# A change to a kernel

A Trainium2 kernel in Tile. Each change is traced through the code before it is run; then its result is given, and at the end why.

## The inputs

From the reference program:

~~~python
D_MODEL = 1024
BATCH = 1
SEQ = 512
DEPTH = 2
N_A_LAYERS = DEPTH // 2
N_B_LAYERS = DEPTH - N_A_LAYERS
HG_EXPAND = 128
HG_HEADS = D_MODEL // HG_EXPAND
HG_DV = D_MODEL // HG_HEADS
HG_CHUNK = 32
ATT_HEAD_DIM = 64
ATT_Q_HEADS = D_MODEL // ATT_HEAD_DIM
ATT_KV_HEADS = 2
ATT_GROUP = ATT_Q_HEADS // ATT_KV_HEADS
WINDOW = 128
D_FF = 2816
CONV_WIDTH = 3
EPS = 1e-6
F32 = jnp.float32
GRID_W = 64
CTX_LEN = 256
N_MIXERS = 4
Q_BLOCK = 128
NORM_EPS = 1e-6
NEG_INF = -1e30
ROPE_BASE = 10000.0
ROPE_DIM = 64
MLA_HEADS = 8
MLA_Q_RANK = 384
MLA_KV_RANK = 256
MLA_NOPE = 128
MLA_ROPE = ROPE_DIM
MLA_V = 128
MLA_WIDTH = MLA_HEADS * MLA_V
HY_WIDTH = D_MODEL
HY_ORDER = 2
HY_SHORT = 3
HY_EMB = 33
HY_BANDS = (HY_EMB - 1) // 2
HY_FILT_HIDDEN = 64
HY_DECAY_TARGET = 1e-2
HY_FAST_DECAY = 0.3
HY_SLOW_DECAY = 1.5
SWA_Q_HEADS = 16
SWA_KV_HEADS = 4
SWA_GROUP = SWA_Q_HEADS // SWA_KV_HEADS
SWA_HEAD_DIM = ROPE_DIM
SWA_WINDOW = 128
SWA_WIDTH = SWA_Q_HEADS * SWA_HEAD_DIM
def setup_inputs(seed=0):
    out = dict(first_inputs(seed))
    for name, value in second_inputs(seed + 1).items():
        if name != "x":
            out[name + "_2"] = value
    return out
def setup_inputs(seed=0):
    import zlib
    import numpy as np
    out = dict(_drawn_inputs(seed))
    spreads = {}
    factors = {'hg_norm': 2.819,
     'hg_lb_logits': 6.912,
     'hg_out_norm': 4.362,
     'kv_norm': 8.0,
     'attn_norm': 8.0,
     'attn_sinks': 2.993,
     'ffn_norm': 3.039,
     'ffn_conv_b': 4.276,
     'final_norm': 2.858,
     'ctx_2': 7.584,
     'c_ctx_2': 3.128,
     'norm_g_2': 8.0,
     'ada_b_2': 7.149,
     'final_g_2': 2.801,
     'mla_q_norm_g_2': 8.0,
     'mla_kv_norm_g_2': 8.0,
     'mla_w_uq_2': 3.449,
     'hy_conv_b_2': 8.0,
     'hy_filt_freq_2': 8.0}
    for name, (base, spread) in spreads.items():
        noise = np.random.default_rng([zlib.crc32(name.encode()), seed]).standard_normal(out[name].shape)
        drawn = base * np.exp(spread * noise) if base else spread * noise
        out[name] = __import__('jax').numpy.asarray(drawn.astype(out[name].dtype))
    for name, factor in factors.items():
        out[name] = (out[name] * factor).astype(out[name].dtype)
    return out
~~~

## The kernel

This version passes the check below. Parts that the changes do not touch are left out, as marked.

~~~python
import math
from contextlib import ExitStack, contextmanager
import numpy as np
import concourse.bacc as bacc
import concourse.bass as bass
import concourse.tile as tile
from concourse import mybir
from concourse.bass_utils import run_bass_kernel_spmd
F32 = mybir.dt.float32
F32R = mybir.dt.float32r
I32 = mybir.dt.int32
U8 = mybir.dt.uint8
AF = mybir.ActivationFunctionType
ALU = mybir.AluOpType
AX = mybir.AxisListType
PSUM = bass.MemoryType.PSUM
P = 128
T = 512
D = 1024
KD = D // P
NT = T // P
EPS = 1e-6
DFF = 2816
NFF = DFF // P
HFF = NFF // 2
WU = 1024
class Vecs:
    def __init__(self):
        self.cols = []
        self.at = {}
        self.n = 0
    def add(self, name, v):
        v = np.asarray(v).reshape(-1)
        k = v.size // P
        self.at[name] = (self.n, k)
        self.cols.append(v.reshape(k, P).T)
        self.n += k
def w_feat(w):
    k, n = w.shape
    return np.ascontiguousarray(w.reshape(k // P, P, n // P, P).transpose(2, 1, 0, 3)).reshape(n // P, P, k)
def w_tok(w, cols, kper):
    k, n = w.shape
    a = w.reshape(k // P // kper, kper, P, n // cols, cols).transpose(3, 0, 2, 1, 4)
    return np.ascontiguousarray(a).reshape(n // cols, k // P // kper, P, kper * cols)
def x_feat(x):
    t, d = x.shape
    return np.ascontiguousarray(x.T.reshape(d // P, P, t).transpose(1, 0, 2))
def layout(inp):
    a = {}
    g = {k: np.asarray(v) for k, v in inp.items()}
    vec = Vecs()
    a["xT"] = x_feat(g["x"][0])
    w = g["hg_w_in"][0]
    a["hg_q"] = w_feat(w[:, :D])
    a["hg_f"] = w_feat(w[:, D : 2 * D])
    a["hg_i"] = w_tok(w[:, 2 * D : 3 * D], 512, 2)
    a["hg_g"] = w_tok(w[:, 3 * D :], 512, 2)
    a["hg_o"] = w_feat(g["hg_w_out"][0])
    vec.add("hg_norm", g["hg_norm"])
    vec.add("lb0", g["hg_lb_logits"][0])
    vec.add("lb1", g["hg_lb_logits"][1])
    vec.add("hg_on", g["hg_out_norm"])
    for l in range(2):
        up = g["ffn_w_up"][l]
        a[f"up{l}"] = np.stack([w_feat(up[:, :DFF]), w_feat(up[:, DFF:])], 1)
        dn = g["ffn_w_down"][l]
        a[f"dn{l}"] = np.stack([w_feat(dn[: DFF // 2]), w_feat(dn[DFF // 2 :])])
        vec.add(f"ffn_norm{l}", g["ffn_norm"][l])
        for j in range(3):
            vec.add(f"cw{l}{j}", g["ffn_conv_w"][l, j])
        vec.add(f"cb{l}", g["ffn_conv_b"][l])
    perm = np.concatenate([np.r_[64 * j : 64 * j + 64, 512 + 64 * j : 576 + 64 * j] for j in range(8)])
    a["wk"] = w_feat(g["w_kv"][:, :P])
    a["wv"] = w_feat(g["w_kv"][:, P:])
    a["wq"] = w_feat(g["attn_w_q"][0][:, perm])
    a["wo"] = w_feat(g["attn_w_o"][0][perm, :])
    vec.add("kv_norm", g["kv_norm"])
    vec.add("attn_norm", g["attn_norm"])
    a["sinks"] = np.ascontiguousarray(np.broadcast_to(g["attn_sinks"], (P, 16)))
    qi = np.arange(P)[:, None] + P
    dist = qi - np.arange(2 * P)[None, :]
    slopes = 2.0 ** (-8.0 * np.arange(1, 17) / 16)
    bias = np.where((dist >= 0) & (dist < 128), -8.0 * slopes[:, None, None] * dist, -1e30)
    a["alibi"] = np.ascontiguousarray(bias.transpose(1, 0, 2).astype(np.float32))
    aw = g["ada_w_2"].reshape(2, KD, P, 3, D)
    a["ada"] = np.ascontiguousarray(aw.transpose(0, 3, 1, 2, 4))
# ... lines 87 to 105 left out
    ukn = w_feat(uk[:, :, :P].reshape(256, 1024))
    ukv = w_tok(uk[:, :, P:].reshape(256, 1024), 256, 2)[:, 0]
    a["m_q"] = np.concatenate([uqn[0::2], uqn[1::2]], 2)
    a["m_k"] = np.concatenate([uqr, ukn[0::2], ukn[1::2]], 2)
# ... lines 110 to 112 left out
    inv = 10000.0 ** (-np.arange(n, dtype=np.float64) / n)
    tt = np.arange(T)
    ang = np.concatenate([(tt // 64)[:, None] * inv, (tt % 64)[:, None] * inv], 1)
    pi_ = np.arange(P)
    sgn = np.where(pi_ % 64 < 32, -1.0, 1.0)
# ... lines 118 to 131 left out
    feat = np.concatenate([tpos, np.cos(bands * wpos), -np.sin(bands * wpos)], 1)
    order = np.r_[0:T:2, 1:T:2]
    a["hf_x"] = np.ascontiguousarray(feat[order].T.astype(np.float32))
    a["hf_w0"] = g["hy_filt_w_in_2"][0]
    wh = g["hy_filt_w_hid_2"][0]
    a["hf_w1"] = wh[0]
    a["hf_w2"] = np.concatenate([wh[1], wh[1]], 1)
    fb = np.concatenate([g["hy_filt_b_2"][0], g["hy_filt_freq_2"][0]], 0).T
    a["hf_bf"] = np.concatenate([fb, fb], 0)
# ... lines 141 to 154 left out
    for b in (1, 2, 4, 8, 16, 32, 64):
        ms.append((s // (2 * b) == t // (2 * b)) & (s % (2 * b) < b) & (t % (2 * b) >= b))
    a["masks"] = np.ascontiguousarray(np.stack(ms, 1).astype(np.uint8)).view(np.int32)
    a["ident"] = np.eye(P, dtype=np.float32)
    return a, vec.at
def build(nc, tc, a, vat, out, ctx, stop=None):
    def pool(name, space=None):
        if space is None:
            return ctx.enter_context(tc.tile_pool(name=name, bufs=1))
        return ctx.enter_context(tc.tile_pool(name=name, bufs=1, space=space))
    cp = pool("const")
    sp = pool("sb")
    dp = ctx.enter_context(tc.tile_pool(name="dram", bufs=1, space=bass.MemoryType.DRAM))
    phase = [None, None, None]
    cnt = [0]
    BUFS = dict(xh=8, xl=8, raw=3, whi=3, wlo=3)
    def sb(tag, n=512, dt=F32, bufs=None):
        cnt[0] += 1
        if tag in ("t", "sq", "sqt", "rb"):
            b = phase[2][tag]
            if isinstance(b, tuple):
                tag, b = b
            return phase[0].tile([P, n], dt, name=f"{tag}_{cnt[0]}", tag=tag, bufs=b)
        return sp.tile([P, n], dt, name=f"{tag}_{cnt[0]}", tag=tag, bufs=bufs or BUFS[tag])
    def pt(tag, n=512, dt=F32, bufs=1):
        cnt[0] += 1
        return phase[0].tile([P, n], dt, name=f"{tag}_{cnt[0]}", tag=tag, bufs=bufs)
    def ppair(bufs):
        return pt("ph", 512, F32R, bufs), pt("pl", 512, F32R, bufs)
    @contextmanager
    def in_phase(name, **banks):
        with tc.tile_pool(name=name, bufs=1, reuse_waits="tile") as p_:
            with tc.tile_pool(name=name + "_ps", bufs=1, space=PSUM, reuse_waits="tile") as q_:
                phase[:] = p_, q_, dict(dict(t=6, sq=2, sqt=2, rb=1), **banks)
                yield
    fill = [None]
    @contextmanager
    def filler(name):
        with tc.tile_pool(name=name, bufs=1, reuse_waits="tile") as p_:
            fill[0] = p_
            yield
    def fl(tag, n=512, dt=F32, bufs=1):
        cnt[0] += 1
        return fill[0].tile([P, n], dt, name=f"{tag}_{cnt[0]}", tag=tag, bufs=bufs)
    def small(n=4):
        cnt[0] += 1
        return sp.tile([P, n], F32, name=f"sm_{cnt[0]}", tag=f"sm{n}", bufs=24)
    def ps(tag="acc", n=512):
        cnt[0] += 1
        return phase[1].tile([P, n], F32, name=f"{tag}_{cnt[0]}", tag=tag, bufs=phase[2][tag])
    def const(name, shape, dt=F32):
        t = cp.tile(shape, dt, name=name)
        nc.sync.dma_start(t, a[name])
        return t
    vec = const("vec", list(a["vec"].shape))
    def vcol(name, k=0):
        o, n = vat[name]
        return vec[:, o + k : o + k + 1]
    def vall(name):
        o, n = vat[name]
        return vec[:, o : o + n]
    h = []
    for k in range(KD):
        t_ = cp.tile([P, T], F32, name=f"h{k}")
        nc.scalar.dma_start(t_, a["xT"][:, k, :])
        h.append(t_)
    ones = cp.tile([P, P], F32, name="ones")
    nc.gpsimd.memset(ones, 1.0)
    def wload(src, n):
        raw = sb("raw", WU)
        nc.sync.dma_start(raw[:, :n], src)
        hi = sb("whi", WU, F32R)
        nc.scalar.copy(hi[:, :n], raw[:, :n])
        lo = sb("wlo", WU, F32R)
        nc.vector.tensor_sub(lo[:, :n], raw[:, :n], hi[:, :n].bitcast(F32))
        return hi, lo
    def mm3(dst, wh, wl, xh, xl, first, last):
        nc.tensor.matmul(dst, wh, xh, start=first, stop=False)
        nc.tensor.matmul(dst, wh, xl, start=False, stop=False)
        nc.tensor.matmul(dst, wl, xh, start=False, stop=last)
    def proj_feat(src, xs):
        ks = len(xs)
        acc = ps()
        parts = -(-ks * P // WU)
        per = -(-ks // parts)
        for k0 in range(0, ks, per):
            k1 = min(ks, k0 + per)
            wh, wl = wload(src[:, k0 * P : k1 * P], (k1 - k0) * P)
            for k in range(k0, k1):
                c = slice((k - k0) * P, (k - k0 + 1) * P)
                mm3(acc, wh[:, c], wl[:, c], xs[k][0], xs[k][1], k == 0, k == ks - 1)
        return acc
    def proj_tok(src, half):
        accs = [ps() for _ in range(NT)]
        for kk in range(KD // 2):
            wh, wl = wload(src[half, kk], 1024)
            for j in range(2):
                k = 2 * kk + j
                c = slice(j * 512, (j + 1) * 512)
                for t_ in range(NT):
                    s = slice(t_ * P, (t_ + 1) * P)
                    xh, xl = xs[k]
                    nc.tensor.matmul(accs[t_], xh[:, s], wh[:, c], start=k == 0, stop=False)
                    nc.tensor.matmul(accs[t_], xl[:, s], wh[:, c], start=False, stop=False)
                    nc.tensor.matmul(accs[t_], xh[:, s], wl[:, c], start=False, stop=k == KD - 1)
        return accs
    def split(src, scale=None, dst=None):
        hi, lo = dst or (sb("xh", 512, F32R), sb("xl", 512, F32R))
        if scale is None:
            nc.scalar.copy(hi, src)
            nc.vector.tensor_sub(lo, src, hi.bitcast(F32))
        else:
            nc.scalar.activation(hi, src, AF.Copy, scale=scale)
            nc.vector.scalar_tensor_tensor(lo, src, scale, hi.bitcast(F32), ALU.mult, ALU.subtract)
        return hi, lo
    def rsqrt(dst, x, n):
        y = small(n)
        nc.vector.tensor_scalar(y.bitcast(I32), x.bitcast(I32), 1, None, ALU.logical_shift_right)
        nc.vector.tensor_scalar(y.bitcast(I32), y.bitcast(I32), -1, 0x5F3759DF, ALU.mult, ALU.add)
        for i in range(3):
            u = small(n)
            nc.vector.scalar_tensor_tensor(u, y, -0.5, x, ALU.mult, ALU.mult)
            nc.vector.tensor_mul(u, u, y)
            o = dst if i == 2 else small(n)
            nc.vector.scalar_tensor_tensor(o, u, 1.5, y, ALU.add, ALU.mult)
            y = o
    def sumsq(tiles, scales=None, n=T, tag="sq"):
        acc = sb(tag)[:, :n]
        for k, t_ in enumerate(tiles):
            q = sb("sqt")[:, :n] if k else acc
            nc.scalar.activation(q, t_, AF.Square, scale=1.0 if scales is None else scales[k])
            if k:
                nc.vector.tensor_add(acc, acc, q)
        return acc
    def tok_sums(acc, nt=NT):
        s = ps("aux0")
        for c in range(nt):
            nc.tensor.matmul(s[:, c : c + 1], acc[:, c * P : (c + 1) * P], ones[:, 0:1], start=True, stop=True)
        return s
    def bcast(rt, nt=NT):
        b = ps("aux0")
        for c in range(nt):
            dg = sb("dg", P, bufs=4)
            nc.vector.tensor_scalar(dg, ident, rt[:, c : c + 1], None, ALU.mult)
            nc.tensor.matmul(b[:, c * P : (c + 1) * P], ones, dg, start=True, stop=True)
        r = sb("rb")
        nc.vector.tensor_copy(r[:, : nt * P], b[:, : nt * P])
        return r
    def transpose4(dst, srcs):
        for c, src in enumerate(srcs):
            nc.tensor.transpose(dst[:, c * P : (c + 1) * P], src, ident)
    def rms_rt(acc, n=D, nt=NT):
        s = tok_sums(acc, nt)
        v = small(nt)
        nc.vector.tensor_scalar(v, s[:, :nt], 1.0 / n, EPS, ALU.mult, ALU.add)
        rt = small(nt)
        rsqrt(rt, v, nt)
        return rt
    def rms_stats(tiles, n=D):
        rt = rms_rt(sumsq(tiles), n)
        return rt, bcast(rt)
    def add_h(n, acc):
        nc.vector.tensor_add(h[n], h[n], acc)
    def finish():
        for k in range(KD):
            nc.sync.dma_start(out[:, k, :], h[k])
    with in_phase("hgrn", acc=4, aux0=2, aux1=2):
        xs = [split(h[k], vcol("hg_norm", k)) for k in range(KD)]
        v0 = proj_tok(a["hg_i"], 0)
        ident = const("ident", [P, P])
        masks = const("masks", [P, 8, P // 4], I32).bitcast(U8)
        rt, rb = rms_stats(h)
        rts = small()
        nc.vector.tensor_scalar(rts, rt, 128.0**-0.5, None, ALU.mult)
        lb = cp.tile([P, 4, KD], F32, name="lb")
        l0, oml = lb[:, 0], lb[:, 1]
        e0, e1 = lb[:, 2], lb[:, 3]
        nc.vector.tensor_tensor(e0, vall("lb0"), vall("lb1"), ALU.subtract)
        nc.scalar.activation(l0, e0, AF.Sigmoid)
        nc.scalar.activation(oml, e0, AF.Sigmoid, scale=-1.0)
        v = [[None] * 2 for _ in range(NT)]
        for half in range(2):
            accs = proj_tok(a["hg_i"], half) if half else v0
            for t_ in range(NT):
                v[t_][half] = pt("ph", bufs=11)
                nc.vector.tensor_scalar(v[t_][half], accs[t_], rts[:, t_ : t_ + 1], None, ALU.mult)
        fg = []
        for n in range(KD):
            acc = proj_feat(a["hg_f"][n], xs)
            u = sb("t")
            nc.vector.tensor_mul(u, acc, rb)
            s = sb("t")
            nc.scalar.activation(s, u, AF.Sigmoid)
            f = pt("hT", bufs=8)
            nc.vector.tensor_scalar(f, s, oml[:, n : n + 1], l0[:, n : n + 1], ALU.mult, ALU.add)
            fg.append(f)
        sg = [[None] * 2 for _ in range(NT)]
        for half in range(2):
            accs = proj_tok(a["hg_g"], half)
            for t_ in range(NT):
                sg[t_][half] = pt("pl", bufs=11)
                nc.scalar.activation(sg[t_][half], accs[t_], AF.Silu, scale=rt[:, t_ : t_ + 1])
        SD = [pt(f"SD{i}").rearrange("p (c t) -> p c t", c=NT) for i in range(3)]
        for t_ in SD:
            nc.gpsimd.memset(t_, 0.0)
        zs = []
        for n in range(KD):
            acc = proj_feat(a["hg_q"][n], xs)
            u = sb("t")
            nc.vector.tensor_mul(u, acc, rb)
            Q = pt("hQ", bufs=3)
            nc.scalar.activation(Q, u, AF.Silu)
            Tt = fg[n]
            K = pt("hK", bufs=3)
            nc.vector.tensor_scalar(K, Tt, -1.0, 1.0, ALU.mult, ALU.add)
            S = SD[n % 3]
            So = pt("hS", 512, bufs=3)
            S1 = pt("hS1", 256, bufs=3)
            def diag(m):
                sc = ps(f"aux{n % 2}")
                for c in range(NT):
                    cs = slice(c * P, (c + 1) * P)
                    nc.tensor.matmul(sc[:, cs], K[:, cs], Q[:, cs], start=True, stop=True)
                nc.vector.copy_predicated(S, masks[:, m : m + 1, :].broadcast_to([P, NT, P]), sc.rearrange("p (c t) -> p c t", c=NT))
            diag(0)
            nc.vector.tensor_mul(Q, Q, Tt)
            b = 1
            m = 1
            while b < T:
                if b <= 64:
                    diag(m)
                    m += 1
                elif b == 128:
                    sc = ps(f"aux{n % 2}")
                    for j in range(2):
                        ks = slice(2 * j * P, (2 * j + 1) * P)
                        qs = slice((2 * j + 1) * P, (2 * j + 2) * P)
                        nc.tensor.matmul(sc[:, j * P : (j + 1) * P], K[:, ks], Q[:, qs], start=True, stop=True)
                    nc.scalar.copy(S1, sc[:, :256])
                else:
                    sc = ps(f"aux{n % 2}")
                    for j in range(2):
                        nc.tensor.matmul(sc[:, j * 256 : (j + 1) * 256], K[:, j * P : (j + 1) * P], Q[:, 256:], start=True, stop=True)
                    nc.scalar.copy(So, sc)
                nb = T // b
                if nb > 2:
                    tv = Tt.rearrange("p (n two b) -> p n two b", two=2, b=b)
                    qv = Q.rearrange("p (n two b) -> p n two b", two=2, b=b)
                    kv = K.rearrange("p (n two b) -> p n two b", two=2, b=b)
                    nc.vector.tensor_mul(qv[:, :, 1, :], qv[:, :, 1, :], tv[:, :, 0, 0:1].broadcast_to([P, nb // 2, b]))
                    nc.vector.tensor_mul(kv[:, :, 0, :], kv[:, :, 0, :], tv[:, :, 1, 0:1].broadcast_to([P, nb // 2, b]))
                    nc.vector.tensor_mul(tv[:, :, 0, 0], tv[:, :, 0, 0], tv[:, :, 1, 0])
                b *= 2
            o = ps(f"aux{n % 2}")
            half, cc = n // 4, slice((n % 4) * P, (n % 4 + 1) * P)
            for tt in range(NT):
                for sc_ in range(tt + 1):
                    if sc_ == tt:
                        blk = S[:, tt, :]
                    elif tt - sc_ == 1 and tt % 2 == 1:
                        blk = S1[:, (sc_ // 2) * P : (sc_ // 2 + 1) * P]
                    else:
                        o0 = sc_ * 256 + (tt - 2) * P
                        blk = So[:, o0 : o0 + P]
                    nc.tensor.matmul(o[:, tt * P : (tt + 1) * P], blk, v[sc_][half][:, cc], start=sc_ == 0, stop=sc_ == tt)
            ss = small()
            junk = pt(f"z{n % 2}", bufs=1)
            for tt in range(NT):
                nc.scalar.activation(junk[:, tt * P : (tt + 1) * P], o[:, tt * P : (tt + 1) * P], AF.Square, accum_out=ss[:, tt : tt + 1])
            vv = small()
            nc.vector.tensor_scalar(vv, ss, 1.0 / P, EPS, ALU.mult, ALU.add)
            ro = small()
            rsqrt(ro, vv, NT)
            z = pt(f"z{n % 2}", bufs=1)
            zt = ps(f"aux{n % 2}")
            for tt in range(NT):
                cs = slice(tt * P, (tt + 1) * P)
                nc.vector.scalar_tensor_tensor(z[:, cs], o[:, cs], ro[:, tt : tt + 1], sg[tt][half][:, cc], ALU.mult, ALU.mult)
                nc.tensor.transpose(zt[:, cs], z[:, cs], ident)
            zs.append(split(zt, vcol("hg_on"), ppair(11)))
        for n in range(KD):
            acc = proj_feat(a["hg_o"][n], zs)
            add_h(n, acc)
    if stop == "A":
        return finish()
    def ffn(l, filler=iter(())):
        rt, rb = rms_stats(h)
        xs = [split(h[k], vcol(f"ffn_norm{l}", k)) for k in range(KD)]
        for half in range(2):
            prods = []
            for j in range(HFF):
                n = half * HFF + j
                acc = proj_feat(a[f"up{l}"][n, 0], xs)
                g = sb("t")
                nc.vector.tensor_mul(g, acc, rb)
                c = sb("t")
                nc.scalar.activation(c, g, AF.Identity, bias=vcol(f"cb{l}", n), scale=vcol(f"cw{l}2", n))
                for d in (1, 2):
                    nc.vector.scalar_tensor_tensor(c[:, d:], g[:, : T - d], vcol(f"cw{l}{2 - d}", n), c[:, d:], ALU.mult, ALU.add)
                nc.scalar.activation(c, c, AF.Silu)
                nc.vector.tensor_mul(c, c, rb)
                acc = proj_feat(a[f"up{l}"][n, 1], xs)
                p = g
                nc.vector.tensor_mul(p, acc, c)
                prods.append(split(p, None, ppair(11)))
                next(filler, None)
                next(filler, None)
            for n in range(KD):
                acc = proj_feat(a[f"dn{l}"][half, n], prods)
                add_h(n, acc)
                next(filler, None)
        for _ in filler:
            pass
    def ada(l, third, vecs, res):
        accs = [fl("aacc", D, bufs=2) for _ in vecs]
        for k in range(KD):
            raw = fl("araw", D, bufs=2)
            nc.sync.dma_start(raw, a["ada"][l, third, k])
            for acc, v_ in zip(accs, vecs):
                if k == 0:
                    nc.vector.tensor_scalar(acc, raw, v_[:, k : k + 1], None, ALU.mult)
                else:
                    nc.vector.scalar_tensor_tensor(acc, raw, v_[:, k : k + 1], acc, ALU.mult, ALU.add)
            yield
        for acc in accs:
            sp_ = ps("aux0")
            for j in range(KD):
                nc.tensor.matmul(sp_[:, j : j + 1], acc[:, j * P : (j + 1) * P], ones[:, 0:1], start=True, stop=True)
            cnt[0] += 1
            o = cp.tile([P, KD], F32, name=f"ada_{cnt[0]}")
            nc.vector.tensor_add(o, sp_[:, :KD], vall(f"ada_b{l}")[:, third * KD : (third + 1) * KD])
            res.append(o)
    def gains(l, sc):
        cnt[0] += 1
        o = cp.tile([P, KD], F32, name=f"gain_{cnt[0]}")
        nc.vector.scalar_tensor_tensor(o, sc, 1.0, vall(f"norm_g{l}"), ALU.add, ALU.mult)
        return o
    def modulated(x, gain, rb, shift, n=T, dst=None):
        hi, lo = dst or (sb("xh", 512, F32R), sb("xl", 512, F32R))
        t_ = sb("t")[:, :n]
        nc.vector.scalar_tensor_tensor(t_, x, gain, rb[:, :n], ALU.mult, ALU.mult)
        nc.scalar.activation(hi[:, :n], t_, AF.Identity, bias=shift)
        nc.vector.scalar_tensor_tensor(lo[:, :n], t_, shift, hi[:, :n].bitcast(F32), ALU.add, ALU.subtract)
        return hi, lo
    mods = {}
    def ada_all():
        sv = [cp.tile([P, KD], F32, name=f"silu_c{i}") for i in range(2)]
        nc.scalar.activation(sv[0], vall("c"), AF.Silu)
        nc.scalar.activation(sv[1], vall("cc"), AF.Silu)
        for l in range(2):
            for third in range(3):
                mods[l, third] = []
                yield from ada(l, third, sv if l == 0 and third < 2 else sv[:1], mods[l, third])
    with in_phase("ffn0", acc=6, aux0=2), filler("ada"):
        ffn(0, ada_all())
    (shift, shift_c), (scale, scale_c), (gate_y,) = (mods[0, i] for i in range(3))
    (shift1,), (scale1,), (gate1,) = (mods[1, i] for i in range(3))
    if stop == "B":
        return finish()
    with in_phase("swa", acc=4, aux0=2, aux1=2):
        rt, rb = rms_stats(h)
        big = [pt(f"big{i}", KD * T, F32R).rearrange("p (j t) -> p j t", j=KD) for i in range(2)]
        xkv = [split(h[k], vcol("kv_norm", k), (big[0][:, k], big[1][:, k])) for k in range(KD)]
# ... lines 518 to 521 left out
        acc = proj_feat(a["wk"][0], xkv)
        kT = pt("kT")
        nc.vector.tensor_mul(kT, acc, rb)
        acc = proj_feat(a["wv"][0], xkv)
        vT = sb("t")
        nc.vector.tensor_mul(vT, acc, rb)
        vps = ps("aux1")
        transpose4(vps, [vT[:, c * P : (c + 1) * P] for c in range(NT)])
        vtok = pt("vtok")
        nc.scalar.copy(vtok, vps)
        xs = [split(h[k], vcol("attn_norm", k)) for k in range(KD)]
        oh, ol = [pt(f"big{i}", KD * T, F32R).rearrange("p (j t) -> p j t", j=KD) for i in range(2)]
        for G in range(2):
            qT = []
            for j in range(4 * G, 4 * G + 4):
                acc = proj_feat(a["wq"][j], xs)
                q = pt("qT", bufs=6)
                nc.vector.tensor_mul(q, acc, rb)
                qT.append(q)
            for c in range(NT):
                cq = slice(c * P, (c + 1) * P)
                ns = 1 if c == 0 else 2
                w = ns * P
                s0 = (c + 1) * P - w
                opv = ps("aux1")
                for kv in range(2):
                    r = slice(64 * kv, 64 * kv + 64)
                    m = small()
                    e = []
                    for pr in range(2):
                        sc = ps("aux0")
                        for i in range(2):
                            j = 2 * pr + i
                            hd = 8 * kv + 4 * G + j
                            sl = slice(i * 256, i * 256 + w)
                            nc.tensor.matmul(sc[:, sl], qT[j][r, cq], kT[r, s0 : s0 + w], start=True, stop=True)
                            et = pt("e", 256, bufs=8)
                            nc.vector.tensor_tensor_reduce(et[:, :w], sc[:, sl], alibi[:, hd, 256 - w :], 0.125, sinks[:, hd : hd + 1], ALU.add, ALU.max, m[:, j : j + 1])
                            e.append(et)
                    h0 = 8 * kv + 4 * G
                    nm = small()
                    nc.vector.tensor_scalar(nm, m, -1.0, None, ALU.mult)
# ... lines 564 to 568 left out
                    for j in range(4):
                        nc.scalar.activation(e[j][:, :w], e[j][:, :w], AF.Exp, bias=nm[:, j : j + 1], accum_out=den[:, j : j + 1])
                    rd = small()
                    nc.vector.tensor_add(den, den, es)
# ... lines 573 to 575 left out
                    for b in range(ns):
                        tp = ps("aux1")
                        transpose4(tp, [e[j][:, b * P : (b + 1) * P] for j in range(4)])
                        pT = pt("pT", bufs=4)
                        nc.scalar.copy(pT, tp)
                        st = s0 // P + b
                        nc.tensor.matmul(opv[r, :], vtok[:, st * P + 64 * kv : st * P + 64 * kv + 64], pT, start=b == 0, stop=b == ns - 1)
                o_h, o_l = oh[:, 4 * G : 4 * G + 4, cq], ol[:, 4 * G : 4 * G + 4, cq]
                ov = opv.rearrange("p (j t) -> p j t", j=4)
                nc.scalar.copy(o_h, ov)
                nc.vector.tensor_sub(o_l, ov, o_h.bitcast(F32))
        os_ = [(oh[:, j, :], ol[:, j, :]) for j in range(KD)]
# ... lines 588 to 592 left out
    spec = dp.tile([2, 4, 2, P, 1024], F32, name="spec")
    def dft_tables(which, get):
        res = []
        for i in which:
            raw = sb("raw", WU)
            nc.sync.dma_start(raw[:, :512], a["dft"][i])
            th, tl = get("th", 512, F32R, len(which)), get("tl", 512, F32R, len(which))
            split(raw[:, :512], None, (th, tl))
            res.append([x.rearrange("p (t f) -> p t f", t=2) for x in (th, tl)])
        return res
    def dft(o, tab, xh, xl):
        th, tl = tab
        for ft in range(2):
            fs = slice(ft * P, (ft + 1) * P)
            for t_ in range(2):
                mm3(o[:, ft * 256 : ft * 256 + 256], th[:, t_, fs], tl[:, t_, fs], xh[:, t_], xl[:, t_], t_ == 0, t_ == 1)
    def filters():
        tabs = dft_tables((0, 1, 2, 3), fl)
        x = fl("fko", 1024, bufs=2)[:, :512]
        nc.sync.dma_start(x[:33, :], a["hf_x"])
        ws = []
        for i in range(3):
            w_ = fl(f"hw{i}", P if i == 2 else 64)
            nc.sync.dma_start(w_[: 33 if i == 0 else 64, :], a[f"hf_w{i}"])
            ws.append(w_)
        bf = fl("hbf", 6)
        nc.sync.dma_start(bf, a["hf_bf"])
        fbs = fl("hfbs", 3)
        nc.vector.tensor_mul(fbs, bf[:, 3:6], bf[:, 0:3])
        MAGIC = 12582912.0
        C1 = 6.28125
        C2 = float(np.float32(2 * math.pi - C1))
        C3 = float(2 * math.pi - C1 - float(np.float32(2 * math.pi - C1)))
        yield
        for i in range(3):
            kk, m = (33 if i == 0 else 64), (P if i == 2 else 64)
            o = ps("aux0")
            nc.tensor.matmul(o[:m, :], ws[i][:kk, :m], x[:kk, :], start=True, stop=True)
            arg, n_ = fl("fh", 1024)[:, :512], fl("fo", 1024)[:, :512]
            ar, nr = arg[:m, :], n_[:m, :]
# ... lines 633 to 639 left out
            nc.scalar.activation(x[:m, :], ar, AF.Sin)
            yield
        hd, hh = fl("hd", 512, F32R), fl("fob", 512, F32R)
        nc.scalar.copy(hd[:64, :], x[:64, :])
        nc.scalar.copy(hh[64:, :], x[64:, :])
        nc.vector.tensor_sub(hd[64:, :], x[64:, :], hh[64:, :].bitcast(F32))
        for ch in range(4):
            dec = fl("dec", 1024)
            nc.sync.dma_start(dec, a["hf_dec"][ch])
            for o_ in range(2):
                wr = fl("hwo", 512)
                nc.sync.dma_start(wr, a["hf_wo"][o_, ch])
                for pm in range(2):
                    w_ = fl("hwc", 256)
                    nc.vector.tensor_tensor(w_, wr[:, :256], wr[:, 256:], ALU.subtract if pm else ALU.add)
                    w2h, w2l = fl("hwh", 256, F32R), fl("hwl", 256, F32R)
                    split(w_, None, (w2h, w2l))
                    fh, fo = fl("fh", 1024, F32R), fl("fo", 1024, F32R)
                    for hf in range(2):
                        o = ps("aux1")
                        for t_ in range(2):
                            ts_ = slice((2 * hf + t_) * P, (2 * hf + t_ + 1) * P)
                            os = o[:, t_ * 256 : t_ * 256 + 256]
                            nc.tensor.matmul(os, hd[:, ts_], w2h, start=True, stop=False)
                            nc.tensor.matmul(os, hd[:, ts_], w2l, start=False, stop=True)
                        hs = slice(hf * 512, hf * 512 + 512)
                        v_ = fl("fv", 512)
                        nc.vector.tensor_mul(v_, o, dec[:, hs])
                        split(v_, None, (fh[:, hs], fo[:, hs]))
                    f4, o4 = (x_.rearrange("p (e t c) -> p e t c", e=2, t=2) for x_ in (fh, fo))
                    pe_, po_ = ps("aux0"), ps("aux0")
                    dft(pe_, tabs[2 * pm], f4[:, 0], o4[:, 0])
                    dft(po_, tabs[2 * pm + 1], f4[:, 1], o4[:, 1])
                    ob = fl("fob", 512)
                    nc.scalar.copy(ob, po_)
                    ko = fl("fko", 1024, bufs=2)
                    nc.vector.tensor_add(ko[:, :512], pe_, ob)
                    if pm:
                        nc.vector.tensor_tensor(ko[:, 512:], ob, pe_, ALU.subtract)
                    else:
                        nc.vector.tensor_tensor(ko[:, 512:], pe_, ob, ALU.subtract)
                    nc.sync.dma_start(spec[o_, ch, pm], ko)
                    yield
    with in_phase("ffn1", acc=4, aux0=2, aux1=2, t=5), filler("filt"):
        ffn(1, filters())
    if stop == "D":
        return finish()
    with in_phase("mla", rb=2, acc=2, aux0=1, sc=2, tp=1):
        A = gains(0, scale)
        Ac = gains(0, scale_c)
        AF_ = cp.tile([P, KD], F32, name="AF_")
        nc.vector.tensor_mul(AF_, A, vall("final_norm"))
        NC = 256
        NK = T + NC
        ctx_ = []
        for k in range(0, KD, 2):
            t_ = sb("t")
            nc.sync.dma_start(t_.rearrange("p (k t) -> p k t", k=2), a["ctxT"][:, k : k + 2])
            ctx_ += [t_[:, :NC], t_[:, NC:]]
# ... lines 699 to 702 left out
        for k in range(KD):
            o0 = (k % 2) * NC
            dst = cb[k // 2][:, o0 : o0 + NC], cb[4 + k // 2][:, o0 : o0 + NC]
            xc.append(modulated(ctx_[k], Ac[:, k : k + 1], rbc, shift_c[:, k : k + 1], NC, dst))
        s1 = sumsq(h)
        s2 = sumsq(h, [vcol("final_norm", k) for k in range(KD)])
# ... lines 709 to 711 left out
        nc.vector.tensor_mul(m2, r1, r1)
        nc.vector.tensor_mul(m2, m2, sp2[:, :NT])
        nc.vector.tensor_scalar(m2, m2, 1.0 / D, EPS, ALU.mult, ALU.add)
        r2 = small()
# ... lines 716 to 719 left out
        xs = [modulated(h[k], AF_[:, k : k + 1], rb12, shift[:, k : k + 1]) for k in range(KD)]
# ... lines 721 to 723 left out
        nc.sync.dma_start(rope, a["rope"])
        def two(src):
            wh, wl = wload(src, D)
            oc, ox = ps(), ps()
            for o, xx, n in ((oc, xc, NC), (ox, xs, T)):
                for k in range(KD):
                    cs = slice(k * P, (k + 1) * P)
                    mm3(o[:, :n], wh[:, cs], wl[:, cs], xx[k][0][:, :n], xx[k][1][:, :n], k == 0, k == KD - 1)
            return oc, ox
        lat, sq = [], [None, None]
# ... lines 734 to 748 left out
        def swapped(o):
            x_ = sb("t")
            for qd in range(4):
                nc.scalar.copy(x_[32 * qd : 32 * qd + 32, :], o[32 * (qd ^ 1) : 32 * (qd ^ 1) + 32, :])
            return x_
        def roped(dst, o, ct, st):
            x_ = swapped(o)
            nc.vector.tensor_mul(dst, o, ct)
            nc.vector.tensor_mul(x_, x_, st)
            nc.vector.tensor_add(dst, dst, x_)
# ... lines 759 to 776 left out
        for n in range(KD):
# ... lines 778 to 781 left out
            if n == 1:
# ... lines 783 to 786 left out
                nc.vector.tensor_mul(sinq, rope[:, 1], rbq)
        def mmk(o, wh, wl, w0, xx, cols):
            for k in range(len(xx)):
                cs = slice(w0 + k * P, w0 + (k + 1) * P)
                mm3(o, wh[:, cs], wl[:, cs], xx[k][0][:, cols], xx[k][1][:, cols], k == 0, k == len(xx) - 1)
# ... lines 792 to 829 left out
        SCALE = 192.0**-0.5
        zs = []
# ... lines 832 to 836 left out
                o = ps("aux0")
                for c in range(NT):
                    cs = slice(c * P, (c + 1) * P)
                    sc = ps("sc", 1024)
# ... lines 841 to 874 left out
    with in_phase("hyena", acc=2, aux0=1, tr=1, f=3, inv=1, sq=("ob", 1), sqt=("pmv", 1), t=2):
        A1 = gains(1, scale1)
        rt, rb = rms_stats(h)
        xs = [modulated(h[k], A1[:, k : k + 1], rb, shift1[:, k : k + 1]) for k in range(KD)]
        tabs = dft_tables((0, 1, 2, 3, 4, 5), pt)
        inv_tabs = [tabs[4], tabs[5], tabs[1], tabs[3]]
        def conv_proj(n):
            acc = proj_feat(a["hy_in"][n], xs)
            c = pt("x", bufs=6)
            nc.scalar.activation(c, acc, AF.Identity, bias=vcol("hb", n), scale=vcol("hw1", n))
            nc.vector.scalar_tensor_tensor(c[:, 1:], acc[:, : T - 1], vcol("hw0", n), c[:, 1:], ALU.mult, ALU.add)
            nc.vector.scalar_tensor_tensor(c[:, : T - 1], acc[:, 1:], vcol("hw2", n), c[:, : T - 1], ALU.mult, ALU.add)
            return c
        def long_conv(o_, ch, z):
# ... lines 889 to 899 left out
            Z = []
# ... lines 901 to 972 left out
        rt, rb = rms_stats(h)
# ... lines 974 to 976 left out
def trace(nc, a, vat, out, stop=None):
    with tile.TileContext(nc) as tc:
        with ExitStack() as ctx:
            build(nc, tc, a, vat, out, ctx, stop)
def kernel(**inputs):
    arrays, vat = layout(inputs)
    nc = bacc.Bacc("TRN2", target_bir_lowering=False, num_devices=1)
    aps = {}
    for name, v in arrays.items():
        aps[name] = nc.dram_tensor(f"in_{name}", v.shape, mybir.dt.from_np(v.dtype), kind="ExternalInput").ap()
    out = nc.dram_tensor("out_y", (P, KD, T), F32, kind="ExternalOutput").ap()
    trace(nc, aps, vat, out)
    r = run_bass_kernel_spmd(nc, [{f"in_{n}": v for n, v in arrays.items()}], core_ids=[0])
    y = np.asarray(r.results[0]["out_y"])
    return np.ascontiguousarray(y.transpose(2, 1, 0)).reshape(1, T, D)
~~~

## The check

Each version is built for the chip and then run in the instruction-level simulator with its race detector on. The run must end, and the outputs must be finite and agree with the reference within bounds. A version can fail by a data race, a semaphore race, a deadlock, NaN or inf, wrong values, a read of memory that it has not written, or a refusal by the build. The simulator fills memory that was never written with NaN and refuses most reads of bytes that still belong to an earlier tile. Tile gives a tile its slot at its first write; tiles of one tag take their slots in the order in which the code first writes them, while other ready work may be reordered; a deadlock over slots is found when the kernel is built. The race detector takes semaphore waits and drains, with what follows from them, as order. Queue order serves between TensorE's matmuls and transposes, except in the row-tile case below; on another engine it does not order a compute instruction's write after an earlier compute instruction's read, whatever the distance. It also counts as data races, when nothing orders them, two engines on one PSUM bank and 32-partition quadrant, reads included; two matmuls from different row tiles of one tiling mode into one bank and quadrant; and two Pool instructions in which different Q7 cores both read or both write the same 16 partitions, the cores being counted from each operand's start partition. A wait on an engine's compute instruction covers its earlier compute instructions. Most reads of SBUF or PSUM bytes last written under another tensor's name are refused, padding included.

## Change 1, to the kernel above

~~~diff
--- before.py
+++ after.py
@@ -53,8 +53,10 @@
     w = g["hg_w_in"][0]
     a["hg_q"] = w_feat(w[:, :D])
     a["hg_f"] = w_feat(w[:, D : 2 * D])
-    a["hg_i"] = w_tok(w[:, 2 * D : 3 * D], 512, 2)
-    a["hg_g"] = w_tok(w[:, 3 * D :], 512, 2)
+    a["hg_i0"] = w_tok(w[:, 2 * D : 2 * D + 512], 512, 2)
+    a["hg_g0"] = w_tok(w[:, 3 * D : 3 * D + 512], 512, 2)
+    a["hg_i1"] = w_tok(w[:, 2 * D + 512 : 3 * D], 256, 4)
+    a["hg_g1"] = w_tok(w[:, 3 * D + 512 :], 256, 4)
     a["hg_o"] = w_feat(g["hg_w_out"][0])
     vec.add("hg_norm", g["hg_norm"])
     vec.add("lb0", g["hg_lb_logits"][0])
@@ -244,10 +246,24 @@
                 c = slice((k - k0) * P, (k - k0 + 1) * P)
                 mm3(acc, wh[:, c], wl[:, c], xs[k][0], xs[k][1], k == 0, k == ks - 1)
         return acc
-    def proj_tok(src, half):
-        accs = [ps() for _ in range(NT)]
+    def proj_tok_q(src, xs):
+        for qt in range(2):
+            ws = [wload(src[qt, i], 1024) for i in range(2)]
+            for t_ in range(NT):
+                s = slice(t_ * P, (t_ + 1) * P)
+                acc = ps()
+                for k in range(KD):
+                    wh, wl = ws[k // 4]
+                    c = slice((k % 4) * 256, (k % 4 + 1) * 256)
+                    xh, xl = xs[k]
+                    nc.tensor.matmul(acc[:, :256], xh[:, s], wh[:, c], start=k == 0, stop=False)
+                    nc.tensor.matmul(acc[:, :256], xl[:, s], wh[:, c], start=False, stop=False)
+                    nc.tensor.matmul(acc[:, :256], xh[:, s], wl[:, c], start=False, stop=k == KD - 1)
+                yield qt, t_, acc[:, :256]
+    def proj_tok(src, xs, tags):
+        accs = [ps(tg) for tg in tags]
         for kk in range(KD // 2):
-            wh, wl = wload(src[half, kk], 1024)
+            wh, wl = wload(src[0, kk], 1024)
             for j in range(2):
                 k = 2 * kk + j
                 c = slice(j * 512, (j + 1) * 512)
@@ -318,9 +334,11 @@
     def finish():
         for k in range(KD):
             nc.sync.dma_start(out[:, k, :], h[k])
-    with in_phase("hgrn", acc=4, aux0=2, aux1=2):
+    with in_phase("hgrn", acc=2, aux0=2, aux1=2, aux2=2, sq=1):
         xs = [split(h[k], vcol("hg_norm", k)) for k in range(KD)]
-        v0 = proj_tok(a["hg_i"], 0)
+        TOKA = ("aux1", "aux1", "aux2", "aux2")
+        TOKB = ("aux0", "aux0", "aux1", "aux1")
+        v0 = proj_tok(a["hg_i0"], xs, TOKA)
         ident = const("ident", [P, P])
         masks = const("masks", [P, 8, P // 4], I32).bitcast(U8)
         rt, rb = rms_stats(h)
@@ -333,66 +351,83 @@
         nc.scalar.activation(l0, e0, AF.Sigmoid)
         nc.scalar.activation(oml, e0, AF.Sigmoid, scale=-1.0)
         v = [[None] * 2 for _ in range(NT)]
-        for half in range(2):
-            accs = proj_tok(a["hg_i"], half) if half else v0
+        def values(accs):
             for t_ in range(NT):
-                v[t_][half] = pt("ph", bufs=11)
-                nc.vector.tensor_scalar(v[t_][half], accs[t_], rts[:, t_ : t_ + 1], None, ALU.mult)
+                v[t_][0] = pt("ph", bufs=11)
+                nc.scalar.activation(v[t_][0], accs[t_], AF.Copy, scale=rts[:, t_ : t_ + 1])
+        sg = [[None] * 2 for _ in range(NT)]
+        def gates(accs):
+            for t_ in range(NT):
+                sg[t_][0] = pt("pl", bufs=11)
+                nc.scalar.activation(sg[t_][0], accs[t_], AF.Silu, scale=rt[:, t_ : t_ + 1])
+        def second_half(dst, src, tag, func, r_):
+            for qt, t_, acc in proj_tok_q(src, xs):
+                if qt == 0:
+                    dst[t_][1] = pt(tag, bufs=11)
+                nc.scalar.activation(dst[t_][1][:, qt * 256 : qt * 256 + 256], acc, func, scale=r_[:, t_ : t_ + 1])
+        values(v0)
         fg = []
         for n in range(KD):
             acc = proj_feat(a["hg_f"][n], xs)
             u = sb("t")
             nc.vector.tensor_mul(u, acc, rb)
-            s = sb("t")
-            nc.scalar.activation(s, u, AF.Sigmoid)
+            nc.scalar.activation(u, u, AF.Sigmoid)
             f = pt("hT", bufs=8)
-            nc.vector.tensor_scalar(f, s, oml[:, n : n + 1], l0[:, n : n + 1], ALU.mult, ALU.add)
+            nc.vector.tensor_scalar(f, u, oml[:, n : n + 1], l0[:, n : n + 1], ALU.mult, ALU.add)
             fg.append(f)
-        sg = [[None] * 2 for _ in range(NT)]
-        for half in range(2):
-            accs = proj_tok(a["hg_g"], half)
-            for t_ in range(NT):
-                sg[t_][half] = pt("pl", bufs=11)
-                nc.scalar.activation(sg[t_][half], accs[t_], AF.Silu, scale=rt[:, t_ : t_ + 1])
-        SD = [pt(f"SD{i}").rearrange("p (c t) -> p c t", c=NT) for i in range(3)]
-        for t_ in SD:
-            nc.gpsimd.memset(t_, 0.0)
-        zs = []
-        for n in range(KD):
+        gates(proj_tok(a["hg_g0"], xs, TOKB))
+        def queries(n):
             acc = proj_feat(a["hg_q"][n], xs)
             u = sb("t")
             nc.vector.tensor_mul(u, acc, rb)
             Q = pt("hQ", bufs=3)
             nc.scalar.activation(Q, u, AF.Silu)
+            return Q
+        SD = [pt(f"SD{i}").rearrange("p (c t) -> p c t", c=NT) for i in range(3)]
+        for t_ in SD:
+            nc.gpsimd.memset(t_, 0.0)
+        zs = []
+        Qs = {0: queries(0), 1: queries(1)}
+        for n in range(KD):
+            if n + 2 < KD:
+                Qs[n + 2] = queries(n + 2)
+            aux = f"aux{n % 3}"
+            Q = Qs.pop(n)
             Tt = fg[n]
             K = pt("hK", bufs=3)
-            nc.vector.tensor_scalar(K, Tt, -1.0, 1.0, ALU.mult, ALU.add)
+            nc.scalar.activation(K, Tt, AF.Identity, bias=ones[:, 0:1], scale=-1.0)
             S = SD[n % 3]
             So = pt("hS", 512, bufs=3)
             S1 = pt("hS1", 256, bufs=3)
-            def diag(m):
-                sc = ps(f"aux{n % 2}")
+            def diag():
+                sc = ps(aux)
                 for c in range(NT):
                     cs = slice(c * P, (c + 1) * P)
                     nc.tensor.matmul(sc[:, cs], K[:, cs], Q[:, cs], start=True, stop=True)
-                nc.vector.copy_predicated(S, masks[:, m : m + 1, :].broadcast_to([P, NT, P]), sc.rearrange("p (c t) -> p c t", c=NT))
-            diag(0)
+                return sc.rearrange("p (c t) -> p c t", c=NT)
+            def masked(m):
+                nc.vector.copy_predicated(S, masks[:, m : m + 1, :].broadcast_to([P, NT, P]), diag())
+            masked(0)
             nc.vector.tensor_mul(Q, Q, Tt)
             b = 1
             m = 1
             while b < T:
-                if b <= 64:
-                    diag(m)
+                if b <= 16:
+                    masked(m)
                     m += 1
+                elif b <= 64:
+                    sc = diag()
+                    for r0 in range(0, P, 2 * b):
+                        nc.scalar.copy(S[r0 : r0 + b, :, r0 + b : r0 + 2 * b], sc[r0 : r0 + b, :, r0 + b : r0 + 2 * b])
                 elif b == 128:
-                    sc = ps(f"aux{n % 2}")
+                    sc = ps(aux)
                     for j in range(2):
                         ks = slice(2 * j * P, (2 * j + 1) * P)
                         qs = slice((2 * j + 1) * P, (2 * j + 2) * P)
                         nc.tensor.matmul(sc[:, j * P : (j + 1) * P], K[:, ks], Q[:, qs], start=True, stop=True)
                     nc.scalar.copy(S1, sc[:, :256])
                 else:
-                    sc = ps(f"aux{n % 2}")
+                    sc = ps(aux)
                     for j in range(2):
                         nc.tensor.matmul(sc[:, j * 256 : (j + 1) * 256], K[:, j * P : (j + 1) * P], Q[:, 256:], start=True, stop=True)
                     nc.scalar.copy(So, sc)
@@ -401,11 +436,15 @@
                     tv = Tt.rearrange("p (n two b) -> p n two b", two=2, b=b)
                     qv = Q.rearrange("p (n two b) -> p n two b", two=2, b=b)
                     kv = K.rearrange("p (n two b) -> p n two b", two=2, b=b)
-                    nc.vector.tensor_mul(qv[:, :, 1, :], qv[:, :, 1, :], tv[:, :, 0, 0:1].broadcast_to([P, nb // 2, b]))
-                    nc.vector.tensor_mul(kv[:, :, 0, :], kv[:, :, 0, :], tv[:, :, 1, 0:1].broadcast_to([P, nb // 2, b]))
-                    nc.vector.tensor_mul(tv[:, :, 0, 0], tv[:, :, 0, 0], tv[:, :, 1, 0])
+                    if b == 128:
+                        nc.vector.tensor_scalar(qv[:, 1, 1, :], qv[:, 1, 1, :], tv[:, 1, 0, 0:1], None, ALU.mult)
+                        nc.vector.tensor_scalar(kv[:, 0, 0, :], kv[:, 0, 0, :], tv[:, 0, 1, 0:1], None, ALU.mult)
+                    else:
+                        nc.vector.tensor_mul(qv[:, :, 1, :], qv[:, :, 1, :], tv[:, :, 0, 0:1].broadcast_to([P, nb // 2, b]))
+                        nc.vector.tensor_mul(kv[:, :, 0, :], kv[:, :, 0, :], tv[:, :, 1, 0:1].broadcast_to([P, nb // 2, b]))
+                        nc.vector.tensor_mul(tv[:, :, 0, 0], tv[:, :, 0, 0], tv[:, :, 1, 0])
                 b *= 2
-            o = ps(f"aux{n % 2}")
+            o = ps(aux)
             half, cc = n // 4, slice((n % 4) * P, (n % 4 + 1) * P)
             for tt in range(NT):
                 for sc_ in range(tt + 1):
@@ -418,20 +457,24 @@
                         blk = So[:, o0 : o0 + P]
                     nc.tensor.matmul(o[:, tt * P : (tt + 1) * P], blk, v[sc_][half][:, cc], start=sc_ == 0, stop=sc_ == tt)
             ss = small()
-            junk = pt(f"z{n % 2}", bufs=1)
+            z = pt(f"z{n % 3}")
             for tt in range(NT):
-                nc.scalar.activation(junk[:, tt * P : (tt + 1) * P], o[:, tt * P : (tt + 1) * P], AF.Square, accum_out=ss[:, tt : tt + 1])
+                nc.scalar.activation(z[:, tt * P : (tt + 1) * P], o[:, tt * P : (tt + 1) * P], AF.Square, accum_out=ss[:, tt : tt + 1])
             vv = small()
             nc.vector.tensor_scalar(vv, ss, 1.0 / P, EPS, ALU.mult, ALU.add)
             ro = small()
             rsqrt(ro, vv, NT)
-            z = pt(f"z{n % 2}", bufs=1)
-            zt = ps(f"aux{n % 2}")
+            z = pt(f"z{n % 3}")
+            zt = ps(aux)
             for tt in range(NT):
                 cs = slice(tt * P, (tt + 1) * P)
                 nc.vector.scalar_tensor_tensor(z[:, cs], o[:, cs], ro[:, tt : tt + 1], sg[tt][half][:, cc], ALU.mult, ALU.mult)
                 nc.tensor.transpose(zt[:, cs], z[:, cs], ident)
             zs.append(split(zt, vcol("hg_on"), ppair(11)))
+            if n == 1:
+                second_half(v, a["hg_i1"], "ph", AF.Copy, rts)
+            if n == 2:
+                second_half(sg, a["hg_g1"], "pl", AF.Silu, rt)
         for n in range(KD):
             acc = proj_feat(a["hg_o"][n], zs)
             add_h(n, acc)
~~~

### Trace

1. The diff in order.
 - Layout: `hg_i` and `hg_g` become `hg_i0`, `hg_g0` (512 columns, kper 2) and `hg_i1`, `hg_g1` (256 columns, kper 4).
 - `proj_tok_q` is new and uses tag `acc`; `proj_tok` now takes `xs` and PSUM tags.
 - Phase banks become acc=2 and aux0, aux1, aux2 at 2 each, with SBUF `sq` at 1.
 - Values and gates move to ScalarE. Their second halves run after heads 1 and 2, with tags `ph`, `pl`.
 - The sigmoid runs in place. `queries` runs two heads ahead on `hQ`.
 - K is made on ScalarE. For b = 32 and 64, rectangle copies replace the masks.
 - At b == 128 only two blocks are scaled. The z tags become three, and the heads rotate over three aux tags.

2. Weight shapes. `w_tok(w[:, 2 * D + 512 : 3 * D], 256, 4)` has k=1024, n=512, so it gives (2, 2, 128, 1024). `src[qt, i]` holds k tiles 4i to 4i+3, each 256 columns wide, and `ws[k // 4]` with `(k % 4) * 256` addresses them: k=0 takes 0:256 of load 0, k=5 takes 256:512 of load 1, k=7 takes 768:1024. `hg_i0` is (1, 4, 128, 1024) and is read as `src[0, kk]` for kk 0 to 3. The indices fit.

3. PSUM banks. 2+2+2+2 = 8, each tile one 2 KiB bank. The first `proj_tok` holds aux1 twice and aux2 twice; `rms_stats` then needs only aux0, one tile for sums and one for the broadcast. The values need `rts`, which comes from the aux0 sums, so no cycle forms. TOKB later takes aux0 twice, free after `rb` is copied and `v` computed, and aux1 twice, free after `values(v0)`. A head holds `o` and `zt` together in its aux tag, which is two slots; every `sc` is consumed before `zt`.

4. `acc=2` in `proj_tok_q`: each acc is one accumulation group over 256 columns, start only at k == 0, and one ScalarE read ends it. A third acc waits for the first one's activation, which stands earlier. Two weight loads are held per qt. With 3 slots, the fourth load waits for matmuls of qt 0, also earlier.

5. `ph`, 11 slots. First writes: v[.][0] (4), z0, z1, v[.][1] (4), z2, making 11. z3 is written after head 3's matmuls, the last readers of v[.][0]; z3 to z6 take those four slots. Does z7 need z0's slot, which `hg_o` still reads? In strict rotation the 16th tile would land on the fifth slot, z0's, and that would be a deadlock.
 The printed swa code settles whether slots rotate. `opv` and `tp` share `aux1` with two slots. With ns=2 the first writes are tp, opv, tp, tp, tp, and opv stays live over all of them for kv=1. Strict rotation would put the third tp on opv's slot, so the passing code requires any freed slot to serve. z7 therefore takes a slot of v[.][1], whose last read is head 7's `o` matmul, before the split.

6. `pl`: sg[.][0] (4), z0, z1, z2, sg[.][1] (4) make 11. Head 3's `scalar_tensor_tensor` is the last read of sg[.][0], ahead of z3's lo. z7 finds sg[.][1] read out in the same way.

7. `rt` and `rts` now live until heads 2 and 1 in tag `sm4`, 24 slots. Each head writes 9 small tiles (ss, vv, ro, and 6 in `rsqrt`). Two slots stay held and the other 22 recycle among temporaries read within their own head. By the free-slot behaviour of step 5 this does not block.

8. `hQ` and readiness. At n=0, `queries(2)` fills the third slot. At n=1, `queries(3)` waits for Q0, whose last matmul is in head 0. The last is `queries(7)` at n=5, waiting for Q4, complete in head 4. Head 4 is the first to read v[.][1] and sg[.][1], columns 0:128; both 256-column parts were written after heads 1 and 2.

9. Rectangles against masks. `sc` has key position s on partitions and query t on the free axis, from `matmul(sc, K, Q)`. The mask is same 2b group, s in its lower half, t in its upper. For b=32 the copies are partitions 0:32 with t 32:64 and partitions 64:96 with t 96:128. For b=64 it is partitions 0:64 with t 64:128. These are exactly the mask's cells, for all four chunks. Starts are 0 and 64. Masks 0 to 5 still serve the diagonal and b=1 to 16. The initial memset leaves only the lower triangle as zeros, and no copy touches it. The line assigning `s` and `t` in `layout` is left out; the orientation follows from `S` serving as lhsT over s.

10. Engine mix on S. VectorE writes by `copy_predicated`, then ScalarE copies, then TensorE reads. All are tracked accesses of one tile, so waits are generated. The ScalarE reads of an `sc` bank follow its matmuls, and the next `diag` uses the other slot or waits for release. No bank is touched by two engines unordered.

11. b == 128, with nb = 4. Afterwards only b = 256 reads K[:, 0:256] and Q[:, 256:]. Of the old scaling, Q chunk 3 (`qv[:, 1, 1]`) and K chunk 0 (`kv[:, 0, 0]`) are needed, by `tv[:, 1, 0, 0:1]` and `tv[:, 0, 1, 0:1]`. Q chunk 1 and K chunk 2 are not read again. The `tv` product is unused too, since nb = 2 at b = 256. The scalars are [128, 1] fp32, and same-engine hazards get Tile's waits.

12. K on ScalarE: Identity with bias `ones[:, 0:1]` and scale -1.0 gives 1 - f. It reads `Tt` before the b=1 update, a tracked read before write. The Trainium skill (ScalarE: Activation LUTs) gives out = func(scale * in + bias) with a pointer bias. `AF.Copy` with a per-partition scale is likewise an affine form. The in-place sigmoid is element for element.

13. Squares into `z{n % 3}`: the first z tile is never read, only `ss` is, and the second z waits for its release. SBUF: one extra z tag is +2048 bytes per partition, `sq` from 2 to 1 is -2048. Only one `sq` tile is live in this phase, so it suffices.

14. Forecast. No failure was reached. The riskiest new access is z7's claim on `ph` with z0 still live, together with `rt` held across the small tiles. It is closed by `opv = ps("aux1")` beside `tp = ps("aux1")`, which already relies on out-of-rotation reuse. Next is the partial scaling at b == 128, closed by the operands of the b == 256 matmul. A pass is expected.

Verdict before the run: it passes the check (chance of passing: 88 in 100).

### Result

The version passed the check.

## Why change 1 passed

A near version deadlocked:

~~~text
DeadlockException: Deadlock detected!
Tile aux0_41_272 (needed by I-273, InstMatmult from kernel.py::308) is waiting for a slot of tag 'aux0' of pool 'hgrn_ps' (bufs=2); all of that tag's slots are held by aux0_17_121, aux0_18_122.
Tile acc_73_398 (needed by I-405, InstMatmult from kernel.py::234) is waiting for a slot of tag 'acc' of pool 'hgrn_ps' (bufs=2); all of that tag's slots are held by acc_61_326, acc_67_362.
Tile whi_93_509 (needed by I-510, InstTensorCopy from kernel.py::229) is waiting for a slot of tag 'whi' of pool 'sb' (bufs=3); all of that tag's slots are held by whi_75_401, whi_81_437, whi_87_473.
[cut]
~~~

From that version to this one:

~~~diff
--- before.py
+++ after.py
@@ -337,6 +337,6 @@
     with in_phase("hgrn", acc=2, aux0=2, aux1=2, aux2=2, sq=1):
         xs = [split(h[k], vcol("hg_norm", k)) for k in range(KD)]
-        TOKA = ("aux0", "aux0", "aux1", "aux1")
-        TOKB = ("aux2", "aux2", "acc", "acc")
+        TOKA = ("aux1", "aux1", "aux2", "aux2")
+        TOKB = ("aux0", "aux0", "aux1", "aux1")
         v0 = proj_tok(a["hg_i0"], xs, TOKA)
         ident = const("ident", [P, P])
~~~

The place most easily broken is the PSUM tag given to the first token projection. `v0 = proj_tok(a["hg_i0"], xs, TOKA)` fills four accumulators, and they stay held until `values(v0)` reads them with `scale=rts[:, t_ : t_ + 1]`. That scale comes from `rms_stats(h)`, whose `tok_sums` and `bcast` each open `ps("aux0")`. So no more than one aux0 slot may be held there. `TOKA = ("aux1", "aux1", "aux2", "aux2")` leaves both free.

The near version had `TOKA = ("aux0", "aux0", "aux1", "aux1")`. Its message says aux0_41_272 waits for tag aux0 while aux0_17_121 and aux0_18_122 hold both slots. The eight `split` calls advance the counter to 16, so 17 and 18 are the first two accumulators of `v0`. They wait for `rts`, `rts` waits for the sums, and the sums wait for their slot. The stuck acc and whi tiles are likely consequences: `proj_feat` accumulators wait for `rb`.

The rule, a slot is freed only after its tile's last access, here the read in `values(v0)`, fits the message. The older kernel was protected because its `proj_tok` took `ps()`, tag acc with four slots. In this version TOKB reuses aux0 only after the statistics have been read out. The near version's other TOKB was not separately exposed by a run.

On a chip. No chip run of this version is shown, and a pass in the simulator leaves that open.

The trace in hindsight. The forecast was right. Step 3 decided it: "`rms_stats` then needs only aux0", with `v0` on aux1 and aux2, which is the dependence the near version broke. One remark in step 1 is false: it says values and gates move to ScalarE, but the older kernel already made the gates with `nc.scalar.activation(sg[t_][half], accs[t_], AF.Silu, ...)`, so only the values moved. The forecast does not rest on it. Its closing step ranked `ph` reuse as riskiest, while the near run failed at aux0.

Recounts hold: 11 `ph` first writes through z2, z7 as the 16th, nine small tiles per head, masks 0 to 5. The pass settles the doubt on out-of-rotation slots for z7, the wait for slots under `rt`, and the partial scaling at b == 128. Step 9 rested on the left-out mask orientation, which the pass supports. Step 5 inferred slot behaviour from a partly left-out attention block.

To carry over. When PSUM tags are reassigned so that an accumulator outlives a later computation its reader needs, check that this computation, helpers included, opens no tile of a tag whose slots those accumulators fill.
